# A change to a kernel

A Trainium2 kernel in raw Bass. Each change is traced through the code before it is run; then its result is given, and at the end why.

## The inputs

From the reference program:

~~~python
D_MODEL = 2048
BATCH = 1
SEQ = 256
DEPTH = 1
HEAD_DIM = 128
MIX_WIDTH = D_MODEL
A_WIDTH = MIX_WIDTH // 2
B_WIDTH = MIX_WIDTH - A_WIDTH
A_HEADS = A_WIDTH // HEAD_DIM
B_SUB_DIM = HEAD_DIM // 2
B_HEADS = B_WIDTH // (2 * B_SUB_DIM)
B_VDIM = 2 * B_SUB_DIM
IN_WIDTH = 3 * A_WIDTH + 3 * B_WIDTH
D_FF = 5632
ROPE_THETA = 500000.0
ROPE_FRACTION = 4
DILATED_PATTERNS = ((128, 1), (512, 4), (2048, 16))
Q_BLOCK = 128
EPS = 1e-6
kernel_name = "hybrid_dilated_diff_macaron_block"
_drawn_inputs = setup_inputs
def setup_inputs(seed: int = 0) -> dict:
    key = jax.random.key(seed)
    ks = jax.random.split(key, 20)
    f32 = jnp.float32
    def nrm(k, shape, scale):
        return jax.random.normal(k, shape, f32) * scale
    def gain(k, shape):
        return 1.0 + 0.02 * jax.random.normal(k, shape, f32)
    return {
        "x": jax.random.normal(ks[0], (BATCH, SEQ, D_MODEL), f32),
        "ffn1_norm": gain(ks[1], (DEPTH, D_MODEL)),
        "ffn1_w_in": nrm(ks[2], (DEPTH, D_MODEL, 2 * D_FF), D_MODEL ** -0.5),
        "ffn1_w_out": nrm(ks[3], (DEPTH, D_FF, D_MODEL), D_FF ** -0.5),
        "mix_norm": gain(ks[4], (DEPTH, D_MODEL)),
        "w_in": nrm(ks[5], (DEPTH, D_MODEL, IN_WIDTH), D_MODEL ** -0.5),
        "a_q_norm": gain(ks[6], (DEPTH, HEAD_DIM)),
        "a_k_norm": gain(ks[7], (DEPTH, HEAD_DIM)),
        "b_q_norm": gain(ks[8], (DEPTH, B_SUB_DIM)),
        "b_k_norm": gain(ks[9], (DEPTH, B_SUB_DIM)),
        "lambda_q1": nrm(ks[10], (DEPTH, B_SUB_DIM), 0.1),
        "lambda_k1": nrm(ks[11], (DEPTH, B_SUB_DIM), 0.1),
        "lambda_q2": nrm(ks[12], (DEPTH, B_SUB_DIM), 0.1),
        "lambda_k2": nrm(ks[13], (DEPTH, B_SUB_DIM), 0.1),
        "a_out_norm": gain(ks[14], (DEPTH, HEAD_DIM)),
        "b_out_norm": gain(ks[15], (DEPTH, B_VDIM)),
        "w_out": nrm(ks[16], (DEPTH, MIX_WIDTH, D_MODEL), MIX_WIDTH ** -0.5),
        "ffn2_norm": gain(ks[17], (DEPTH, D_MODEL)),
        "ffn2_w_in": nrm(ks[18], (DEPTH, D_MODEL, 2 * D_FF), D_MODEL ** -0.5),
        "ffn2_w_out": nrm(ks[19], (DEPTH, D_FF, D_MODEL), D_FF ** -0.5),
    }
def setup_inputs(seed=0):
    import zlib
    import numpy as np
    out = dict(_drawn_inputs(seed))
    spreads = {}
    factors = {'ffn1_norm': 4.724,
     'a_q_norm': 5.378,
     'a_k_norm': 5.477,
     'b_q_norm': 6.316,
     'b_k_norm': 5.483,
     'lambda_q1': 200.0,
     'a_out_norm': 99.676,
     'b_out_norm': 123.568,
     'ffn2_norm': 26.12,
     'lambda_q2': 59.568,
     'lambda_k2': 26.12}
    for name, (base, spread) in spreads.items():
        noise = np.random.default_rng([zlib.crc32(name.encode()), seed]).standard_normal(out[name].shape)
        drawn = base * np.exp(spread * noise) if base else spread * noise
        out[name] = __import__('jax').numpy.asarray(drawn.astype(out[name].dtype))
    for name, factor in factors.items():
        out[name] = (out[name] * factor).astype(out[name].dtype)
    return out
~~~

## The kernel

This version passes the check below. Parts that the changes do not touch are left out, as marked.

~~~python
from contextlib import ExitStack
import numpy as np
import concourse.bass as bass
from concourse import mybir
ALU = mybir.AluOpType
ACT = mybir.ActivationFunctionType
F32 = mybir.dt.float32
F32R = mybir.dt.float32r
I32 = mybir.dt.int32
AX_X = mybir.AxisListType.X
P = 128
SEQ = 256
# ... lines 13 to 17 left out
NC = 512
# ... lines 19 to 58 left out
Q1, Q2, X1, Q5, X2, Q3, Q6, Q7, X3, X4, X5, Q4, X6, X7, X8 = range(15)
# ... lines 60 to 116 left out
N_ROPE = 2 * TT * 16 + 2 * TT * 8
N_CONST = P + TT * SEQ + N_ROPE
def hybrid_layer_kernel(nc, x, ffn1_norm, ffn1_w_in, ffn1_w_out, mix_norm, w_in, a_q_norm, a_k_norm, b_q_norm,
                        b_k_norm, lambda_q1, lambda_k1, lambda_q2, lambda_k2, a_out_norm, b_out_norm, w_out,
                        ffn2_norm, ffn2_w_in, ffn2_w_out, consts, out):
# ... lines 122 to 125 left out
    with ExitStack() as ctx:
        def sb(name, shape, dt=F32, stack=ctx):
            return stack.enter_context(nc.sbuf_tensor(name, shape, dt))
        def sem(name):
            return ctx.enter_context(nc.semaphore(name))
        cst = sb("cst", [P, P + N_ROPE])
# ... lines 132 to 138 left out
        h_lo = sb("h_lo", [P, KD, SEQ], F32R)
        w_raw = sb("w_raw", [P, RAW, KT, NC])
        w_hi = sb("w_hi", [P, RING, UK, NC], F32R)
        w_lo = sb("w_lo", [P, RING, UK, NC], F32R)
        gains = sb("gains", [P, 4 * HD + 2 * SUB])
        dump = sb("dump", [P, NC], mybir.dt.bfloat16)
        sumsq = sb("sumsq", [P, TT, 4])
        rstd = sb("rstd", [P, TT])
        lam = sb("lam", [P, 4])
        root = sb("root", [P, 88])
        gain_col = sb("gain_col", [P, 4])
        half_rstd = sb("half_rstd", [P, TT])
        with ExitStack() as hidden:
            act_hi = sb("act_hi", [P, KF, SEQ], F32R, hidden)
            act_lo = sb("act_lo", [P, KF, SEQ], F32R, hidden)
        with ExitStack() as sums:
            b_11 = sb("b_11", [P, KS, NC], F32, sums)
            s_hi = sb("s_hi", [P, 4, KS, P], F32R, sums)
            b_21 = sb("b_21", [P, KS, NC], F32, sums)
            b_22 = sb("b_22", [P, KS, NC], F32, sums)
            b_12 = sb("b_12", [P, KS, NC], F32, sums)
            t_1 = sb("t_1", [P, KS, NC], F32, sums)
            act_raw = sb("act_raw", [P, IN_LOOPS * KT, SEQ], F32, sums)
        s_raw = t_1[:, :, :].rearrange("p k (f s) -> p f k s", s=P)
        t_raw = rows[:, 0, :, :]
        s_out_raw = rows[:, 1, :, :].rearrange("p t (f k s) -> p (t f) k s", k=UK, s=P)
        s_out_rows = rows[:, 1, :, :].rearrange("p t (f s) -> p (t f) s", s=UK * P)
        with ExitStack() as attention:
            mix_hi = sb("mix_hi", [P, KD, SEQ], F32R, attention)
            mix_lo = sb("mix_lo", [P, KD, SEQ], F32R, attention)
            qkv = sb("qkv", [P, 2, 3, TT, NC], F32, attention)
            squares = sb("squares", [P, TT, NC], F32, attention)
            rot = sb("rot", [P, 4, P], F32, attention)
            masked = sb("masked", [P, TT, SEQ], F32, attention)
            mask = sb("mask", [P, TT, SEQ], F32, attention)
            probs = sb("probs", [P, 2, TT, SEQ], F32, attention)
            weights = sb("weights", [P, TT, SEQ], F32, attention)
            qk_t = sb("qk_t", [P, 2, SEQ], F32, attention)
            w_t = sb("w_t", [P, TT, SEQ], F32, attention)
            head_sq = sb("head_sq", [P, TT, HD], F32, attention)
            head_ss = sb("head_ss", [P, TT * HEADS_C], F32, attention)
            head_rstd = sb("head_rstd", [P, TT * HEADS_C], F32, attention)
            lam_in = sb("lam_in", [P, 4, SUB], F32, attention)
            turns_a = sb("turns_a", [P, 2, 4, TT, HD // 8], F32, attention)
            turns_b = sb("turns_b", [P, 2, 4, TT, SUB // 8], F32, attention)
            lam_prod = sb("lam_prod", [P, 2, SUB], F32, attention)
            qk_ss = sb("qk_ss", [P, TT * 8], F32, attention)
            qk_rstd = sb("qk_rstd", [P, TT * 8], F32, attention)
            row_max = sb("row_max", [P, 4], F32, attention)
            neg_max = sb("neg_max", [P, 4], F32, attention)
            row_sum = sb("row_sum", [P, 4], F32, attention)
            row_inv = sb("row_inv", [P, 2, 4], F32, attention)
            neg_lam_inv = sb("neg_lam_inv", [P, 2], F32, attention)
            norm_col = sb("norm_col", [P, KD], F32, attention)
            norm_in = sb("norm_in", [KD, P], F32, attention)
        acc = [ctx.enter_context(nc.psum_tensor(f"acc{i}", [P, TT, NC], F32)) for i in range(2)]
        turn = [ctx.enter_context(nc.psum_tensor(f"turn{i}", [P, TT * NC], F32)) for i in range(2)]
        turn4 = [t[:, :].rearrange("p (k s) -> p k s", s=SEQ) for t in turn]
        qk_turn = turn[0][:, 0:NC].rearrange("p (a s) -> p a s", s=SEQ)
        head_acc = turn[0][:, 0:TT * HD].rearrange("p (t d) -> p t d", d=HD)
        w_turn = turn[0][:, NC:2 * NC].rearrange("p (a s) -> p a s", s=SEQ)
        score = turn[1][:, :].rearrange("p (c t s) -> p c t s", t=TT, s=SEQ)
        partial = [turn[1][:, i * NC:(i + 1) * NC] for i in range(2)]
        product = {1: partial[0], 5: partial[1], 6: turn[0][:, 0:NC], 7: turn[0][:, NC:2 * NC]}
        banks = acc + [turn[1][:, :].rearrange("p (t n) -> p t n", n=NC)]
        ident = cst[:, 0:P]
        at = P
        rope = []
        for half in (16, 8):
            table = cst[:, at:at + 2 * TT * half].rearrange("p (f t r) -> p f t r", f=2, t=TT)
            rope.append((table[:, 0], table[:, 1]))
            at += 2 * TT * half
        g_aq, g_ak, g_ao, g_bo = (gains[:, HD * i:HD * (i + 1)] for i in range(4))
        g_bq, g_bk = (gains[:, 4 * HD + SUB * i:4 * HD + SUB * (i + 1)] for i in range(2))
        x_landed = [sem(f"x_landed{c}") for c in range(4)]
        x_half_landed = sem("x_half_landed")
        w_half_landed = sem("w_half_landed")
        norm_landed = sem("norm_landed")
        norm_turned = sem("norm_turned")
        norm_ready = sem("norm_ready")
# ... lines 219 to 225 stand in the diff
        raw_landed = [sem(f"raw_landed{i}") for i in range(RAW)]
        hi_ready = sem("hi_ready")
        lo_ready = sem("lo_ready")
        units_used = sem("units_used")
        bank_free = [sem(f"bank_free{i}") for i in range(3)]
        rows_ready = sem("rows_ready")
        rows_turned = sem("rows_turned")
        turn_hi = sem("turn_hi")
        turn_split = sem("turn_split")
        x_squared = sem("x_squared")
        dve_chain = sem("dve_chain")
        pool_chain = sem("pool_chain")
        rstd_ready = sem("rstd_ready")
        block_landed = [sem(f"block_landed{i}") for i in range(4)]
        act_hi_ready = sem("act_hi_ready")
        act_ready = sem("act_ready")
        s_raw_ready = sem("s_raw_ready")
        s_hi_ready = sem("s_hi_ready")
        s_ready = sem("s_ready")
        sum_ready = sem("sum_ready")
        partial_copied = sem("partial_copied")
        partial_added = sem("partial_added")
        m1_copied = sem("m1_copied")
        u_added = sem("u_added")
        x_added = sem("x_added")
        up_ready = sem("up_ready")
        gated = sem("gated")
        lam_sums = sem("lam_sums")
        lam_exps = sem("lam_exps")
        qk_squared = sem("qk_squared")
        qk_summed = sem("qk_summed")
        qk_scaled = sem("qk_scaled")
        qk_normed = sem("qk_normed")
        col_ready = sem("col_ready")
        qk_turned = sem("qk_turned")
        qk_t_ready = sem("qk_t_ready")
        scored = sem("scored")
        max_ready = sem("max_ready")
        probs_ready = sem("probs_ready")
        weights_ready = sem("weights_ready")
        w_turned = sem("w_turned")
        w_t_ready = sem("w_t_ready")
        head_done = sem("head_done")
        head_moved = sem("head_moved")
        head_copied = sem("head_copied")
        stored = sem("stored")
        first_half = sem("first_half")
        last_rows = sem("last_rows")
        def place(stage, q):
            if stage == PROJ:
                return PROJ_BANK[q], PROJ_BANK[:q].count(PROJ_BANK[q])
            return q % 2, q // 2
        def wait_read(eng, stage, q):
            b, before = place(stage, q)
            eng.wait_ge(bank_free[b], READS[stage][b] + before + 1)
        def splits(n):
            loops = sum(max(0, min(n, ROWS[r] + FFN_ITERS) - ROWS[r]) for r in (R_FFN1, R_FFN2))
            return n - loops
        def in_raw(piece):
            if piece < B11:
                return w_raw[:, piece, :, :]
            return {B11: b_11, B12: b_12, B21: b_21, B22: b_22, T1: t_1}[piece][:, :, :]
        def paired(i, half):
            return lambda per, first=0: i * (2 * per) + (half * per + first)
        def turned_at(s):
            u, phase = divmod(s, 3)
            return phase == 2 and (u == HEADS or u % HEADS_C == 1 and u > 1)
        def unit_k(parts, v):
            k0, count = sum(parts[:v // 2]), parts[v // 2]
            return (k0 + UK, count - UK) if v % 2 else (k0, UK)
        def tail():
            return [(SEG * (GROUPS - 1) + i, sum(TAIL[:i]), count) for i, count in enumerate(TAIL)]
        xg_at = [1, 0, 1, 0]
        block = ctx.enter_context(nc.Block())
        @block.sync
        def _(sp):
            def load(src, col, k0, count, slot, freed=None):
                if freed is not None:
                    sp.wait_ge(lo_ready, freed)
                sp.dma_start(w_raw[:, slot % RAW, 0:count, :],
                             src[:, k0:k0 + count, bass.ds(col, NC)]).then_inc(raw_landed[slot % RAW], 16)
# ... lines 307 to 379 left out
            sp.dma_start(cst[:, P:P + N_ROPE], consts[:, P + TT * SEQ:N_CONST]).then_inc(const_landed, 16)
# ... lines 381 to 394 left out
            for g in range(GROUPS):
# ... lines 396 to 402 left out
                if g == 0:
                    sp.wait_ge(units_used, UNIT[QKV])
                    sp.dma_start(mask[:, :, :], consts[:, P:P + TT * SEQ]
# ... lines 406 to 421 left out
        def _(pe):
            def unit(u, k0, count, lhs, bank, first, last, halves=False):
                pe.wait_ge(lo_ready, u + 1)
                slot = u % RING
                for kk in range(count):
                    for t in range(TT):
# ... lines 428 to 431 left out
                        mm = nc.tensor.matmul(o, lo, w_hi[:, slot, kk, :], start=False,
                                              stop=last[t] and kk == count - 1)
                        if halves and kk == count - 1 and t == 0:
                            mm.then_inc(first_half, 1)
                mm.then_inc(units_used, 1)
            def chunk(parts, u0, vs, lhs, bank, split=None):
                for v in vs:
                    if split is not None and v % 2 == 0:
                        pe.wait_ge(turn_split, splits(split + v // 2 + 1))
                    k0, count = unit_k(parts, v)
                    unit(u0 + v, k0, count, lhs, bank, (v == 0,) * TT, (v == 2 * len(parts) - 1,) * TT)
# ... lines 443 to 445 left out
            def turn_rows(r, buf, split, pair=None, copied=None):
# ... lines 447 to 452 left out
                for k in range(4):
                    for t in range(TT):
                        mm = nc.tensor.transpose(turn4[pair][:, k, t * P:(t + 1) * P],
                                                 rows[:, buf, t, k * P:(k + 1) * P], ident)
                mm.then_inc(rows_turned, 1)
            def turn_x(c, pair, ks):
                for k in ks:
                    for t in range(TT):
                        at = c * NC + k * P
                        mm = nc.tensor.transpose(turn4[pair][:, k, t * P:(t + 1) * P], x_sb[:, t, at:at + P], ident)
# ... lines 463 to 620 left out
            def ffn(s_in, s_out, r0, n, final):
                hidden_first(s_in, r0)
                with pe.Fori(0, IN_PAIRS) as i:
                    for half in range(2):
                        hidden(s_in, i, half, r0, n)
                down(s_out, r0, n, not final)
            def turn_qk(u):
                g, n = divmod(u, HEADS_C)
                pe.wait_ge(qk_normed, 2 * g + 2)
                if u >= 2:
                    pe.wait_ge(head_copied, u - 1)
                for a in range(2):
                    for t in range(TT):
                        mm = nc.tensor.transpose(qk_turn[:, a, t * P:(t + 1) * P],
                                                 qkv[:, g % 2, a, t, n * HD:(n + 1) * HD], ident)
                mm.then_inc(qk_turned, 1)
            def scores(u):
                pe.wait_ge(qk_t_ready, u + 1)
                if u:
                    pe.wait_ge(probs_ready, u)
                subs = 2 if u < B_HEADS else 1
                width = HD // subs
                for c in range(subs):
                    part = slice(c * width, (c + 1) * width)
                    for t in range(TT):
                        mm = nc.tensor.matmul(score[:, c, t, :], qk_t[part, 0, t * P:(t + 1) * P],
                                              qk_t[part, 1, :], start=True, stop=True)
                mm.then_inc(scored, 1)
            def turn_weights(u):
                pe.wait_ge(weights_ready, u + 1)
                src = weights if u < B_HEADS else probs[:, 0]
                for kt in range(TT):
                    for t in range(TT):
                        mm = nc.tensor.transpose(w_turn[:, kt, t * P:(t + 1) * P],
                                                 src[:, t, kt * P:(kt + 1) * P], ident)
                mm.then_inc(w_turned, 1)
            def values(u):
                g, n = divmod(u, HEADS_C)
                pe.wait_ge(w_t_ready, u + 1)
                wait_read(pe, QKV, 3 * g + 2)
                if u + 1 < HEADS:
                    pe.wait_ge(qk_t_ready, u + 2)
                for t in range(TT):
                    for kt in range(TT):
                        mm = nc.tensor.matmul(head_acc[:, t, :], w_t[:, kt, t * P:(t + 1) * P],
                                              qkv[:, g % 2, 2, kt, n * HD:(n + 1) * HD],
                                              start=kt == 0, stop=kt == TT - 1)
                mm.then_inc(head_done, 1)
            def attention_step(s):
                u, phase = divmod(s, 3)
                if phase == 0:
                    if u % HEADS_C == 2 and u > 2:
                        pe.wait_ge(turn_split, splits(ROWS[R_MIX] + u // HEADS_C))
                    if 1 <= u <= HEADS:
                        turn_weights(u - 1)
                    if u < HEADS:
                        turn_qk(u)
                if phase == 1:
                    if 1 <= u <= HEADS:
                        values(u - 1)
                    if u < HEADS:
                        scores(u)
                if turned_at(s):
                    g = u // HEADS_C - 1
                    pe.wait_ge(head_copied, u)
                    pe.wait_ge(rows_ready, ROWS[R_MIX] + g + 1 - UNREADY)
                    for k in range(4):
                        for t in range(TT):
                            mm = nc.tensor.transpose(turn4[0][:, k, t * P:(t + 1) * P],
                                                     rows[:, g % 2, t, k * P:(k + 1) * P], ident)
                    mm.then_inc(rows_turned, 1)
            def project(n):
                c, j = PROJ_ORDER[n // 2]
                v = 2 * j + n % 2
                bank, before = place(PROJ, c)
                if v == 0 and bank < 2:
                    bank_wait(PROJ, bank, before)
                elif v == 0:
                    pe.wait_ge(max_ready, HEADS)
                if v % 2 == 0:
# ... lines 701 to 713 stand in the diff
                    q = 3 * g + j // 4
                    if j % 4 == 0:
                        bank_wait(QKV, q % 2, q // 2)
                    chunk(PARTS_D, UNIT[QKV] + 8 * q, range(2 * (j % 4), 2 * (j % 4) + 2), h, q % 2,
                          ROWS[R_NORMX] if q == 0 else None)
                    if g == 0 and j == 1:
                        turn_rows(ROWS[R_NORMX] + 3, xg_at[3], splits(ROWS[R_NORMX] + 2))
                    if g:
                        attention_step(SEG * (g - 1) + j)
            for s, n, count in tail():
                for m in range(count):
                    project(n + m)
                attention_step(s)
            for n in range(sum(TAIL), 2 * len(PROJ_ORDER)):
                project(n)
                if n in XG_TURN:
                    c = XG_TURN[n]
                    turn_rows(ROWS[R_NORM2] + c, xg_at[c], splits(ROWS[R_NORM2] + c), 0)
            ffn(IN2, OUT2, ROWS[R_FFN2], 1, True)
        @block.scalar
        def _(act):
            def split_hi(stage, first, last, parts):
                for v in range(first, last):
                    u = UNIT[stage] + v
                    count = unit_k(parts, v % (2 * len(parts)))[1]
                    slot = v // 2 % RAW
                    act.wait_ge(raw_landed[slot], (LANDED[stage][slot] + v // 2 // RAW + 1) * 16)
                    if u >= RING:
                        act.wait_ge(units_used, u - RING + 1)
                    k0 = v % 2 * UK
                    nc.scalar.activation(w_hi[:, u % RING, 0:count, :], w_raw[:, slot, k0:k0 + count, :],
                                         ACT.Copy).then_inc(hi_ready, 1)
            def split_in_hi(s_in, i, half, n, first, last):
                at = paired(i, half)
                for v in range(first, last):
                    later, w = divmod(v, IN_UNITS)
                    piece, k0 = IN_RAW[w]
                    if w in SUM_OF:
                        act.wait_ge(sum_ready, at(4, SUMS * n + SUM_OF[w]))
                    elif piece < B11:
                        act.wait_ge(raw_landed[piece], at(16, (LANDED[s_in][piece] + later + 3) * 16))
                    else:
                        act.wait_ge(block_landed[piece - B11], at(16, (IN_LOOPS * n + 1) * 16))
                    act.wait_ge(units_used, at(IN_UNITS, UNIT[s_in] + IN_FIRST + v - RING + 1))
                    slot = (UNIT[s_in] + IN_FIRST + half * IN_UNITS + v) % RING
                    nc.scalar.activation(w_hi[:, slot, :, :], in_raw(piece)[:, k0:k0 + UK, :],
                                         ACT.Copy).then_inc(hi_ready, 1)
            def split_out_hi(s_out, n, first, last):
                for v in range(first, last):
                    u = UNIT[s_out] + v
                    slot, k0, landed, made = out_source(v)
                    if made:
                        act.wait_ge(sum_ready, SUMS * n + 4 * IN_LOOPS + made)
                    else:
                        act.wait_ge(raw_landed[slot], (LANDED[s_out][slot] + landed) * 16)
                    act.wait_ge(units_used, u - RING + 1)
                    src = t_raw if slot == TSLOT else w_raw[:, slot, k0:k0 + UK, :]
                    nc.scalar.activation(w_hi[:, u % RING, :, :], src, ACT.Copy).then_inc(hi_ready, 1)
            def turn_split_hi(r, dst, k, pair):
                act.wait_ge(rows_turned, r + 1)
                nc.scalar.activation(dst[:, bass.ds(k, 4), :], turn4[pair], ACT.Copy).then_inc(turn_hi, 1)
            def scale_hi(c, ks, done):
                for k in ks:
                    s = nc.scalar.activation(h_hi[:, 4 * c + k, :], turn4[xg_at[c]][:, k, :], ACT.Copy,
                                             scale=norm_col[:, 4 * c + k:4 * c + k + 1])
                s.then_inc(done, 1)
            def scale_norm(c):
                act.wait_ge(rows_turned, c + 1)
                scale_hi(c, range(4), turn_hi)
            def square_x(n, c):
                for t in range(TT):
                    before = 2 * (4 * n + c) + t
                    if before:
                        act.wait_ge(x_squared, before)
                    nc.scalar.activation(dump[:, :], x_sb[:, t, c * NC:(c + 1) * NC],
                                         ACT.Square, accum_out=sumsq[:, t, c:c + 1]).then_inc(x_squared, 1)
            def copy_partial(s_in, at):
                act.wait_ge(units_used, at(IN_UNITS, UNIT[s_in] + IN_FIRST + P1 + 2))
                nc.scalar.activation(rows[:, 0, 0, :], partial[0], ACT.Copy).then_inc(partial_copied, 1)
            def copy_act(at, r0):
# ... lines 794 to 915 left out
            def copy_chunk(q):
                g, kind = divmod(q, 3)
                act.wait_ge(units_used, UNIT[QKV] + UNITS_D * (q + 1))
                if g >= 2:
                    if kind < 2:
                        act.wait_ge(qk_turned, HEADS_C * (g - 1))
                    else:
                        act.wait_ge(head_done, HEADS_C * (g - 1))
                for t in range(TT):
                    s = nc.scalar.activation(qkv[:, g % 2, kind, t, :], acc[q % 2][:, t, :], ACT.Copy,
                                             scale=rstd[:, t:t + 1])
                s.then_inc(bank_free[q % 2], 1)
                if kind < 2:
                    m = 2 * g + kind
                    if m:
                        act.wait_ge(qk_summed, m)
                    wait_read(act, QKV, q)
                    nc.scalar.activation(squares[:, :, :], qkv[:, g % 2, kind, :, :], ACT.Square).then_inc(qk_squared, 1)
            def copy_qk_t(u):
                act.wait_ge(qk_turned, u + 1)
                if u:
                    act.wait_ge(scored, u)
                if u == 0:
                    act.wait_ge(col_ready, 3)
                for a in range(2):
                    n = a + (TT if u < B_HEADS else 0)
                    s = nc.scalar.activation(qk_t[:, a, :], qk_turn[:, a, :], ACT.Copy, scale=gain_col[:, n:n + 1])
                s.then_inc(qk_t_ready, 1)
            def exps(u):
                act.wait_ge(max_ready, u + 1)
                if u:
                    act.wait_ge(w_turned, u)
                    act.wait_ge(weights_ready, u)
                subs = 2 if u < B_HEADS else 1
                for c in range(subs):
                    for t in range(TT):
                        i = TT * c + t
                        src = masked[:, t, :] if subs == 1 else score[:, c, t, :]
                        s = nc.scalar.activation(probs[:, c, t, :], src, ACT.Exp, bias=neg_max[:, i:i + 1],
                                                 scale=SCALE_A if subs == 1 else SCALE_B,
                                                 accum_out=row_sum[:, i:i + 1])
                s.then_inc(probs_ready, 1)
            def copy_w_t(u):
                act.wait_ge(w_turned, u + 1)
                if u:
                    act.wait_ge(head_done, u)
                nc.scalar.activation(w_t[:, :, :], w_turn, ACT.Copy).then_inc(w_t_ready, 1)
            def copy_head(u):
                g, n = divmod(u, HEADS_C)
                act.wait_ge(head_done, u + 1)
                if n == 0:
                    act.wait_ge(rows_turned, ROWS[R_MIX] + max(g - 1, 0))
                    act.wait_ge(rows_ready, ROWS[R_MIX] + g - UNREADY)
                if u:
                    act.wait_ge(head_copied, u)
                for t in range(TT):
                    scale = 1.0 if u < B_HEADS else row_inv[:, u % 2, t:t + 1]
                    s = nc.scalar.activation(rows[:, g % 2, t, n * HD:(n + 1) * HD], head_acc[:, t, :], ACT.Copy,
                                             scale=scale)
                s.then_inc(head_moved, 1)
                act.wait_ge(head_moved, u + 1)
                for t in range(TT):
                    i = TT * n + t
                    s = nc.scalar.activation(head_sq[:, t, :], rows[:, g % 2, t, n * HD:(n + 1) * HD], ACT.Square,
                                             accum_out=head_ss[:, i:i + 1])
                s.then_inc(head_copied, 1)
            def attention_step(s, between=None):
                u, phase = divmod(s, 3)
                if phase == 0:
                    if u < HEADS:
                        copy_qk_t(u)
                    if 1 <= u <= HEADS:
                        copy_w_t(u - 1)
                if phase == 1:
                    if 1 <= u <= HEADS:
                        copy_head(u - 1)
                    if between is not None:
                        split_hi(QKV, between, between + 1, PARTS_D)
                    if u < HEADS:
                        exps(u)
# ... lines 996 to 1002 stand in the diff
            act.wait_ge(norm_turned, 1)
            nc.scalar.activation(norm_col[:, :], turn[0][:, 0:KD], ACT.Copy).then_inc(norm_ready, 1)
            act.wait_ge(norm_ready, 1)
            act.wait_ge(half_turned, 1)
            scale_hi(0, range(2), half_hi)
            act.wait_ge(rows_turned, 1)
            scale_hi(0, range(2, 4), turn_hi)
            split_hi(IN1, 1, 4, PARTS_D)
            act.wait_ge(x_half_landed, 16)
            act.wait_ge(x_landed[0], 16)
            square_x(0, 0)
            scale_norm(1)
            scale_norm(2)
            ffn(IN1, OUT1, ROWS[R_FFN1], 0, lambda: act.wait_ge(x_landed[3], 16), False)
            for g in range(GROUPS):
                for j in range(SEG):
                    if j % 4 == 0 and 3 * g + j // 4 > 0:
                        copy_chunk(3 * g + j // 4 - 1)
                    s = SEG * (g - 1) + j - 1
                    v = 2 * (SEG * g + j) + 4
                    if s >= 0:
                        attention_step(s, v if s % 3 == 1 else None)
                    split_hi(QKV, v + (s >= 0 and s % 3 == 1), v + 2, PARTS_D)
                    if g == 0 and j == 0:
                        wait_read(act, OUT1, 3)
                        square_x(1, 3)
                    if g == 0 and j == 1:
                        turn_split_hi(ROWS[R_NORMX] + 3, h_hi, 12, xg_at[3])
                        act.wait_ge(rstd_ready, 2)
                    if g == 0 and j == 2:
                        act.wait_ge(lam_sums, 1)
                        nc.scalar.activation(lam[:, 2:4], lam[:, 0:2], ACT.Exp).then_inc(lam_exps, 1)
            copy_chunk(3 * GROUPS - 1)
            for s, n, count in tail():
                attention_step(s - 1)
                split_hi(PROJ, n + 4, n + count + 4, PARTS_D)
            attention_step(SEG * GROUPS + 2)
            for v in range(sum(TAIL) + 4, 2 * len(PROJ_ORDER) + 4):
                split_hi(PROJ, v, v + 1, PARTS_D)
                if v in XG_SQUARE:
                    wait_read(act, PROJ, XG_SQUARE[v])
                    square_x(2, XG_SQUARE[v])
                if v - 4 in XG_TURN:
                    c = XG_TURN[v - 4]
                    turn_split_hi(ROWS[R_NORM2] + c, h_hi, 4 * c, 0)
            ffn(IN2, OUT2, ROWS[R_FFN2], 1, lambda: wait_read(act, PROJ, 3), True)
        @block.vector
        def _(dve):
            chain = [0]
            def link(ins):
                chain[0] += 1
                ins.then_inc(dve_chain, 1)
                dve.wait_ge(dve_chain, chain[0])
            def split_lo(stage, first, last, parts):
                for v in range(first, last):
                    count = unit_k(parts, v % (2 * len(parts)))[1]
                    dve.wait_ge(hi_ready, UNIT[stage] + v + 1)
                    k0 = v % 2 * UK
                    slot = (UNIT[stage] + v) % RING
                    nc.vector.tensor_tensor(w_lo[:, slot, 0:count, :], w_raw[:, v // 2 % RAW, k0:k0 + count, :],
                                            w_hi[:, slot, 0:count, :].bitcast(F32),
                                            ALU.subtract).then_inc(lo_ready, 1)
            def split_in_lo(s_in, i, half, first, last):
                at = paired(i, half)
                for v in range(first, last):
                    piece, k0 = IN_RAW[v % IN_UNITS]
                    slot = (UNIT[s_in] + IN_FIRST + half * IN_UNITS + v) % RING
                    dve.wait_ge(hi_ready, at(IN_UNITS, UNIT[s_in] + IN_FIRST + v + 1))
                    nc.vector.tensor_tensor(w_lo[:, slot, :, :], in_raw(piece)[:, k0:k0 + UK, :],
                                            w_hi[:, slot, :, :].bitcast(F32), ALU.subtract).then_inc(lo_ready, 1)
            def split_out_lo(s_out, first, last):
                for v in range(first, last):
                    u = UNIT[s_out] + v
                    slot, k0, _, _ = out_source(v)
                    dve.wait_ge(hi_ready, u + 1)
                    src = t_raw if slot == TSLOT else w_raw[:, slot, k0:k0 + UK, :]
                    nc.vector.tensor_tensor(w_lo[:, u % RING, :, :], src, w_hi[:, u % RING, :, :].bitcast(F32),
                                            ALU.subtract).then_inc(lo_ready, 1)
            def weight_sum(o, a, b, op):
                nc.vector.tensor_tensor(o, a, b, op).then_inc(sum_ready, 1)
# ... lines 1083 to 1096 left out
            def inverse_root(y, src, width, done=None, count=0):
# ... lines 1098 to 1102 left out
                for step in range(3):
# ... lines 1104 to 1108 left out
                    else:
                        last.then_inc(done, 1)
                        dve.wait_ge(done, count)
# ... lines 1112 to 1441 left out
                inverse_root(head_rstd[:, TT * first:TT * last], head_ss[:, TT * first:TT * last], HD)
                for n in range(first, last):
                    for t in range(TT):
                        o = rows[:, g % 2, t, n * HD:(n + 1) * HD]
                        i = TT * n + t
                        s = nc.vector.scalar_tensor_tensor(o, o, head_rstd[:, i:i + 1], g_bo if g < B_GROUPS else g_ao,
                                                           ALU.mult, ALU.mult)
                if last == HEADS_C:
                    s.then_inc(rows_ready, 1)
            def attention_step(s):
                u, phase = divmod(s, 3)
                if phase == 1 and u < HEADS:
                    maxima(u)
            def attention_late(s):
                u, phase = divmod(s, 3)
                if phase == 1:
                    if u < HEADS:
                        finish_weights(u)
                    if u == HEADS - 1:
                        norm_heads(GROUPS - 1, 0, HEADS_C - 1)
                    if u == HEADS:
                        norm_heads(GROUPS - 1, HEADS_C - 1)
                if phase == 2 and 0 < u < HEADS and u % HEADS_C == 0:
                    norm_heads(u // HEADS_C - 1)
            def turn_mixed(s):
                g = s // 3 // HEADS_C - 1
                turn_split_lo(ROWS[R_MIX] + g, mix_hi, mix_lo, 4 * g, 0)
            split_lo(IN1, 0, 1, PARTS_D)
            dve.wait_ge(norm_ready, 1)
            dve.wait_ge(half_hi, 1)
            scale_lo(0, range(2), half_split)
            dve.wait_ge(turn_hi, 1)
            scale_lo(0, range(2, 4), turn_split)
            split_lo(IN1, 1, 4, PARTS_D)
            scale_norm(1)
            scale_norm(2)
            ffn(IN1, OUT1, ROWS[R_FFN1], 0, False)
            for g in range(GROUPS):
                for j in range(SEG):
                    s = SEG * (g - 1) + j - 1
                    if s >= 0:
                        attention_step(s)
                    if turned_at(s):
                        turn_mixed(s)
                    v = 2 * (SEG * g + j) + 4
                    split_lo(QKV, v, v + 1, PARTS_D)
                    if s >= 0:
                        attention_late(s)
                    split_lo(QKV, v + 1, v + 2, PARTS_D)
                    if g == 0 and j == 1:
                        turn_split_lo(ROWS[R_NORMX] + 3, h_hi, h_lo, 12, xg_at[3])
                        norm_factor(1)
                    if j in (6, 9):
                        scale_qk(2 * g + j // 9)
                    if g == 0 and j == 10:
                        negative_lambda()
            for s, n, count in tail():
                attention_step(s - 1)
                if turned_at(s - 1):
                    turn_mixed(s - 1)
                attention_late(s - 1)
                split_lo(PROJ, n + 4, n + count + 4, PARTS_D)
            turn_mixed(SEG * GROUPS + 2)
            for v in range(sum(TAIL) + 4, 2 * len(PROJ_ORDER) + 4):
                split_lo(PROJ, v, v + 1, PARTS_D)
                if v in XG_UPDATE:
                    c = XG_UPDATE[v]
                    update_x(PROJ, c, v - 3)
                    if c == 0:
                        dve.wait_ge(gain_landed, 32)
                    r = ROWS[R_NORM2] + c
                    gain_x(r, c, r if c == 0 else r - 1)
                if v - 4 in XG_TURN:
                    c = XG_TURN[v - 4]
                    turn_split_lo(ROWS[R_NORM2] + c, h_hi, h_lo, 4 * c, 0)
            ffn(IN2, OUT2, ROWS[R_FFN2], 1, True)
        @block.gpsimd
        def _(pool):
            chain = [0]
            def link(ins):
# ... lines 1522 to 1527 stand in the diff
                nc.gpsimd.memset(gain_col[SUB * c:SUB * c + SUB // 4, 2:4], 1.0).then_inc(col_ready, 1)
            pool.wait_ge(col_ready, 3)
            pool.wait_ge(units_used, UNIT[QKV])
            for turns, (cos, sin), norms in ((turns_a, rope[0], (g_aq, g_ak)), (turns_b, rope[1], (g_bq, g_bk))):
                half = turns.shape[4]
                for kind, gain in enumerate(norms):
                    g_1, g_2 = (gain[:, half * n:half * (n + 1)].unsqueeze(1).to_broadcast([P, TT, half]) for n in range(2))
                    for n, (f, g) in enumerate(((cos, g_1), (sin, g_2), (cos, g_2), (sin, g_1))):
                        s = nc.gpsimd.tensor_tensor(turns[:, kind, n, :, :], f, g, ALU.mult)
            link(s)
            for m in range(2 * GROUPS):
                g, kind = divmod(m, 2)
                width = SUB if g < B_GROUPS else HD
                heads, half = NC // width, width // 8
                turns = turns_b if g < B_GROUPS else turns_a
                if m:
                    pool.wait_ge(qk_normed, m)
                pool.wait_ge(qk_scaled, m + 1)
                rows4 = qkv[:, g % 2, kind, :, :].rearrange("p t (h d) -> p t h d", d=width)
                x1, x2 = rows4[:, :, :, 0:half], rows4[:, :, :, half:2 * half]
                temps = [rot[:, n, :].rearrange("p (t h r) -> p t h r", t=TT, h=heads) for n in range(4)]
                for n, v in enumerate((x1, x2, x2, x1)):
                    f = turns[:, kind, n, :, :].unsqueeze(2).to_broadcast([P, TT, heads, half])
                    s = nc.gpsimd.tensor_tensor(temps[n], v, f, ALU.mult)
                link(s)
                nc.gpsimd.tensor_tensor(x1, temps[0], temps[1], ALU.subtract)
                nc.gpsimd.tensor_tensor(x2, temps[2], temps[3], ALU.add).then_inc(qk_normed, 1)
_INS = ["x", "ffn1_norm", "ffn1_w_in", "ffn1_w_out", "mix_norm", "w_in", "a_q_norm", "a_k_norm", "b_q_norm",
        "b_k_norm", "lambda_q1", "lambda_k1", "lambda_q2", "lambda_k2", "a_out_norm", "b_out_norm", "w_out",
        "ffn2_norm", "ffn2_w_in", "ffn2_w_out"]
def kernel(**inputs):
    import concourse.bacc as bacc
    from concourse.bass_utils import run_bass_kernel_spmd
    nc = bacc.Bacc("TRN2", target_bir_lowering=False, num_devices=1, dynamic_dma_scratch_size=1024)
    arrays = {f"in_{name}": np.ascontiguousarray(inputs[name]) for name in _INS}
    arrays["in_consts"] = shape_constants()
    args = [nc.dram_tensor(n, a.shape, mybir.dt.from_np(a.dtype), kind="ExternalInput").ap()
            for n, a in arrays.items()]
    out = nc.dram_tensor("out_y", (1, SEQ, D), F32, kind="ExternalOutput").ap()
    hybrid_layer_kernel(nc, *args, out)
    r = run_bass_kernel_spmd(nc, [arrays], core_ids=[0])
    return r.results[0]["out_y"]
~~~

## The check

Each version is built for the chip and then run in the instruction-level simulator with its race detector on. The run must end, and the outputs must be finite and agree with the reference within bounds. A version can fail by a data race, a semaphore race, a deadlock, NaN or inf, wrong values, a read of memory that it has not written, or a refusal by the build. The simulator fills memory that was never written with NaN and refuses most reads of bytes that still belong to an earlier tile. The race detector takes semaphore waits and drains, with what follows from them, as order. Queue order serves between TensorE's matmuls and transposes, except in the row-tile case below; on another engine it does not order a compute instruction's write after an earlier compute instruction's read, whatever the distance. It also counts as data races, when nothing orders them, two engines on one PSUM bank and 32-partition quadrant, reads included; two matmuls from different row tiles of one tiling mode into one bank and quadrant; and two Pool instructions in which different Q7 cores both read or both write the same 16 partitions, the cores being counted from each operand's start partition. A wait on an engine's compute instruction covers its earlier compute instructions. Most reads of SBUF or PSUM bytes last written under another tensor's name are refused, padding included.

## Change 1, to the kernel above

~~~diff
--- before.py
+++ after.py
@@ -219,7 +219,8 @@
         half_turned = sem("half_turned")
         half_hi = sem("half_hi")
         half_split = sem("half_split")
-        ident_landed = sem("ident_landed")
+        ones_set = sem("ones_set")
+        ident_ready = sem("ident_ready")
         const_landed = sem("const_landed")
         mask_landed = sem("mask_landed")
         gain_landed = sem("gain_landed")
@@ -701,13 +702,18 @@
                     pe.wait_ge(turn_split, splits(ROWS[R_MIX] + j + 1))
                 k0, count = unit_k(PARTS_D, v)
                 unit(UNIT[PROJ] + n, k0, count, (mix_hi, mix_lo), bank, (v == 0,) * TT, (v == UNITS_D - 1,) * TT)
-            pe.wait_ge(ident_landed, 16)
+            def warm(count):
+                for _ in range(count):
+                    nc.tensor.transpose(turn[0][:, NC:NC + P], ident, ident)
+            pe.wait_ge(ident_ready, 1)
+            warm(12)
             pe.wait_ge(x_half_landed, 16)
             turn_x(0, xg_at[0], range(2)).then_inc(half_turned, 1)
             pe.wait_ge(norm_landed, 16)
             nc.tensor.transpose(turn[0][:, 0:KD], norm_in[:, :], ident[0:KD, 0:KD]).then_inc(norm_turned, 1)
             pe.wait_ge(x_landed[0], 16)
             turn_x(0, xg_at[0], range(2, 4)).then_inc(rows_turned, 1)
+            warm(8)
             ffn(IN1, OUT1, ROWS[R_FFN1], 0, False)
             for g in range(GROUPS):
                 for j in range(SEG):
@@ -996,7 +1002,6 @@
                 if turned_at(s):
                     g = u // HEADS_C - 1
                     turn_split_hi(ROWS[R_MIX] + g, mix_hi, 4 * g, 0)
-            act.dma_start(cst[:, 0:P], consts[:, 0:P]).then_inc(ident_landed, 16)
             act.dma_start(norm_in[:, :], ffn1_norm.rearrange("o (k p) -> (o k) p", p=P)).then_inc(norm_landed, 16)
             act.wait_ge(w_half_landed, 16)
             nc.scalar.activation(w_hi[:, 0, :, :], w_raw[:, 0, 0:UK, :], ACT.Copy).then_inc(hi_ready, 1)
@@ -1522,6 +1527,10 @@
                 chain[0] += 1
                 ins.then_inc(pool_chain, 1)
                 pool.wait_ge(pool_chain, chain[0])
+            nc.gpsimd.memset(ident, 1.0).then_inc(ones_set, 1)
+            pool.wait_ge(ones_set, 1)
+            nc.gpsimd.affine_select(ident, ident, [[-1, P]], ALU.is_equal, 0.0, 0, 1).then_inc(ident_ready, 1)
+            pool.wait_ge(ident_ready, 1)
             pool.wait_ge(const_landed, 16 * 17)
             nc.gpsimd.memset(gain_col[0:HD // 4, 0:2], 1.0).then_inc(col_ready, 1)
             for c in range(2):
~~~

### Trace

1. The hunks, in order.
- Hunk 1: semaphore `ident_landed` is replaced by `ones_set` and `ident_ready`.
- Hunk 2 (PE): the wait on `ident_landed` becomes `pe.wait_ge(ident_ready, 1)`. A new `warm(count)` transposes `ident` by `ident` into `turn[0][:, NC:NC + P]`. It is called 12 times before the first `turn_x` and 8 times after the second.
- Hunk 3 (ACT): the DMA of `consts[:, 0:P]` into `cst[:, 0:P]` is removed with its increment.
- Hunk 4 (Pool): `memset(ident, 1.0)`, a wait on `ones_set`, an in-place `affine_select` on `ident`, and a wait on `ident_ready`, all ahead of the `const_landed` wait.

2. Shapes. The transposes address `t * P:(t + 1) * P` within SEQ = 256, so TT = 2. `turn[i]` is `[P, TT * NC]` = [128, 1024] fp32, or 4096 bytes a partition, which is two banks. Columns 0..511 are the first bank and 512..1023 the second. `acc0`, `acc1`, `turn0` and `turn1` take 4 × 2 = 8 banks, unchanged. `warm` writes columns 512..639 of `turn[0]`, in the second bank, on all 128 partitions. The output is fp32 in PSUM from PE, from fp32 SBUF operands, 128 columns wide, within one bank. These operands are legal.

3. Who writes `ident` before its first read? Pool's memset increments `ones_set` to 1. `pool.wait_ge(ones_set, 1)` orders the select after it, which covers the gap between Q7 cores. The select increments `ident_ready` to 1, and PE waits for that before the first `warm` transpose. Both semaphores get one increment and are waited at 1, so no other increment can meet the waits. The bytes are written under the name `cst`, the name under which PE reads them. Every printed read of `ident` is a PE transpose later in PE's stream than that wait.

4. Does the select give the identity? The pattern `[[-1, P]]` with trailing arguments 0 and 1 reads as base 0 and partition multiplier 1, so the value is p − j. At p = 5, j = 5 it is 0, `is_equal` holds and 1.0 stays. At p = 5, j = 6 it is −1 and the fill 0.0 goes in. The Trainium skill does not give the argument order of this instruction, so this reading is likely but not certain. Both Pool instructions start at partition 0 and cover 128 partitions, so each core keeps its own 16 partitions.

5. Does Pool's write meet a DMA into `cst`? SP's printed DMA writes `cst[:, P:P + N_ROPE]`, columns from 128 up, and Pool writes columns 0..127, so the bytes are disjoint. The removed ACT DMA incremented only `ident_landed`, so `const_landed` still counts to 16 × 17 as before. The removed DMA carried no wait, and ACT's next instruction is the `norm_in` DMA, which touches neither tensor. Pool's new instructions wait only on their own increments, so no cycle forms.

6. `warm(12)` against other engines. It runs before `turn_x(0, xg_at[0], range(2)).then_inc(half_turned, 1)` and before the transpose that increments `norm_turned`. ACT's first PSUM read, `activation(norm_col[:, :], turn[0][:, 0:KD], ...)`, follows `act.wait_ge(norm_turned, 1)`. A wait on an engine's compute instruction covers its earlier compute instructions, so all 12 are ordered before it. The 12 writes to the same bytes are full-array PE instructions, for which queue order serves. The printed PSUM readers on DVE sit behind `norm_ready`, which follows from `norm_turned`.

7. `warm(8)` against the startup readers. It comes after the increment that takes `rows_turned` to 1, so no wait on `half_turned`, `norm_turned` or `rows_turned` ≥ 1 covers it. The accesses that can overlap it are:
- ACT's `norm_col` copy from `turn[0][:, 0:KD]`. KD is D_MODEL / P = 16, so this is columns 0..15, the first bank of `turn[0]`, while `warm` is in the second bank.
- ACT's `scale_hi(0, range(2), half_hi)` and `scale_hi(0, range(2, 4), turn_hi)`, which read `turn4[xg_at[0]]`. With `xg_at = [1, 0, 1, 0]` that is `turn[1]`, a different tensor and different banks.
- DVE's `scale_lo(0, ...)`. Its body is left out. Its calls mirror `scale_hi(0, ...)`, and chunk 0 was turned into `turn[1]`.
The Trainium skill, "PSUM — Partial Sum Buffer", states that a collision of two engines needs one bank and quadrant, and that different banks run clean. None of the printed accesses shares the second bank of `turn[0]`.

8. The first readers of the second bank of `turn[0]`. `scale_norm(1)` on ACT waits `rows_turned` ≥ 2 and reads `turn4[xg_at[1]]` = `turn4[0][:, k, :]`. For k = 2 that is columns 512..767, which covers the warm columns, and for k = 3 it is 768..1023. Is that read ordered after `warm(8)`? `rows_turned` reaches 2 only through a PE instruction after the second `turn_x`, and the next PE code is `warm(8)` and then `ffn`. So the increment to 2 lies inside `ffn`, after all 8 warm transposes, and the wait covers them. Chunk 2 uses `turn[1]`. Chunk 3 uses `turn[0]` at `rows_turned` ≥ 4, later still. DVE's `scale_norm` body is left out; its low parts need chunk 1 turned, which PE does after `warm(8)`.

9. Does `warm` destroy live data? At `warm(8)` the live PSUM contents are chunk 0 in `turn[1]` and the norm column in `turn[0][:, 0:16]`. Columns 512..639 hold only what `warm(12)` left. Chunk 1's transposes for k = 2, t = 0 overwrite columns 512..639 afterwards, in PE queue order. The Trainium skill, "TensorE: Matmul & The Clock Gate", states that matmuls start and end in program order, so the identity left by `warm` is replaced before ACT reads it.

10. Written-bits. A warm transpose that clears bits does so over the second bank of `turn[0]` only. Both calls come before `ffn`, so no accumulation group is open there. `product[7]` = `turn[0][:, NC:2 * NC]` is used inside the FFN, in lines left out. After `warm`, bits may be set on columns 512..639. Chunk 1's fp32 transposes cover that whole bank in any case, columns 512..1023, so `warm` adds no bit state beyond what they produce.

11. Weighing. No printed line shows a race, a semaphore fault, a deadlock or an unwritten read. The riskiest new access is `warm(8)`, which no startup semaphore covers. It is closed by its bank, the second of `turn[0]`, against readers of the first bank and of `turn[1]`, and by `act.wait_ge(rows_turned, c + 1)` at c = 1. The remaining doubt is the argument order and acceptance of `affine_select`, which could give a build refusal or wrong values. The forecast is a pass.

Verdict before the run: it passes the check (chance of passing: 85 in 100).

### Result

The version passed the check. It also gave the right result on a Trainium2 chip.

## Why change 1 passed

A near version failed with a data race:

~~~text
RaceCondition: Serialization hazard (Pool instruction with Q7 core 4 writing SBUF partitions 64-79 then Pool instruction with Q7 core 0 writing SBUF partitions 64-79): the earlier instruction is Pool instruction #7 and engine Pool is only synchronized with Pool instructions through #5 when the current instruction issues; two Q7 cores both reading, or both writing, the same 16 SBUF partitions at the same time can corrupt data and hang the Pool engine (seen on trn2 hardware). Make the Pool engine wait for the earlier instruction's completion before it issues the current one.
Earlier instruction:
[cut]
~~~

From that version to this one:

~~~diff
--- before.py
+++ after.py
@@ -1531,4 +1531,5 @@
             pool.wait_ge(ones_set, 1)
             nc.gpsimd.affine_select(ident, ident, [[-1, P]], ALU.is_equal, 0.0, 0, 1).then_inc(ident_ready, 1)
+            pool.wait_ge(ident_ready, 1)
             pool.wait_ge(const_landed, 16 * 17)
             nc.gpsimd.memset(gain_col[0:HD // 4, 0:2], 1.0).then_inc(col_ready, 1)
~~~

The weak place is Pool's own stream. `affine_select(ident, ident, ...)` starts at partition 0 and writes all 128, so Q7 core 4 writes partitions 64-79. Later, `memset(gain_col[SUB * c:SUB * c + SUB // 4, 2:4], 1.0)` at c = 1 writes partitions 64-79 (SUB taken as `B_SUB_DIM`, 64), counted as core 0 from its start partition.

The rule comes from the check and the message: different cores may not write the same 16 partitions unordered, even in different tensors. `pool.wait_ge(ident_ready, 1)` orders the select before that memset. The near version lacks only this line; `const_landed` counts no printed Pool increment. Its instruction #7 is likely the select and #5 likely the `ident` memset that `ones_set` covers; the message does not name them.

Before the change, the printed Pool writes ahead of that memset covered only partitions 0-31 and 0-15, so nothing overlapped.

The Trainium skill, "GPSIMD Engine Reference", agrees that consecutive Pool instructions are no barrier between cores. The near version on a chip is not run.

The trace in hindsight. The forecast was right, but the trace did not see why the line that the near run shows necessary is needed. Step 1 listed Pool's `ident_ready` wait; step 4 compared only the two new Pool instructions, not the `gain_col` memset on partitions 64-79. Step 11 named `warm(8)` as riskiest; steps 7 and 8 close it, with columns 512..639 in the second bank of `turn[0]`.

Step 3 is false at "Every printed read of `ident` is a PE transpose": `affine_select` reads it too, behind `ones_set`. Step 1 miscounts the calls: `warm` is called twice, and issues 12 and then 8 transposes.

Steps 6, 7, 8 and 10 rested on left-out DVE and FFN bodies; step 4 guessed the argument order. The build and the right result on the chip settle that `affine_select` is accepted and yields the identity.

To carry over. When a Pool instruction covering all 128 partitions is added, check the Pool instructions after it for an operand that starts at another partition, such as 64. A wait that covers the new instruction, or an explicit drain, must stand between them where different Q7 cores both read or both write the same 16 partitions, even when the tensors differ.
